# A change to a kernel

A Trainium2 kernel in Tile. Each change is traced through the code before it is run; then its result is given, and at the end why.

## The inputs

From the reference program:

~~~python
D_MODEL = 1024
BATCH = 1
SEQ = 512
DEPTH = 2
GRID_W = 64
CTX_LEN = 256
HEAD_DIM = 64
ROPE_THETA = 10000.0
Q_BLOCK = 128
RMS_EPS = 1e-6
H_A = 8
NOPE_A = 64
ROPE_A = 32
V_A = 64
Q_LORA = 384
KV_LORA = 256
H_B = 8
KV_B = 2
G_B = H_B // KV_B
AB_IN = Q_LORA + KV_LORA + ROPE_A + H_B * HEAD_DIM + 2 * KV_B * HEAD_DIM
AB_OUT = H_A * V_A + H_B * HEAD_DIM
H_C = 16
WIN_R = 8
WIN_C = 16
C_WIDTH = H_C * HEAD_DIM
N_GROUPS = 4
EXPERTS_PER_GROUP = 8
N_EXPERTS = N_GROUPS * EXPERTS_PER_GROUP
TOP_K = 2
D_EXPERT = 512
MOE_BLOCK = 128
N_EVEN = (DEPTH + 1) // 2
N_ODD = DEPTH // 2
RET_HEADS = 4
RET_HEAD_DIM = 128
RET_CHUNK = 128
DSA_HEADS = 8
DSA_HEAD_DIM = 64
DSA_PATTERNS = ((128, 1), (512, 4), (2048, 16))
DSA_BLOCK = 128
T5_BUCKETS = 32
T5_MAX_DIST = 2048
MLSTM_HEADS = 4
MLSTM_HEAD_DIM = 256
MLSTM_CHUNK = 128
MLSTM_CONV = 4
D_FF = 2816
FFN_CONV = 3
LN_EPS = 1e-5
DEEPNORM_ALPHA = (2.0 * DEPTH) ** 0.25
DEEPNORM_BETA = (8.0 * DEPTH) ** -0.25
N_ODD_2 = DEPTH // 2
def setup_inputs(seed=0):
    out = dict(first_inputs(seed))
    for name, value in second_inputs(seed + 1).items():
        if name != "x":
            out[name + "_2"] = value
    return out
def setup_inputs(seed=0):
    import zlib
    import numpy as np
    out = dict(_drawn_inputs(seed))
    spreads = {}
    factors = {'norm_mix': 2.919,
     'mla_q_norm': 5.634,
     'mla_kv_norm': 3.095,
     'gqa_q_norm': 6.619,
     'gqa_k_norm': 6.248,
     'na_rpb': 8.0,
     'moe_b_rg': 8.0,
     'moe_b_re': 4.073,
     'rel_bias_2': 6.45,
     'odd_conv_w_2': 5.348,
     'ffn_conv_b_2': 8.0}
    for name, (base, spread) in spreads.items():
        noise = np.random.default_rng([zlib.crc32(name.encode()), seed]).standard_normal(out[name].shape)
        drawn = base * np.exp(spread * noise) if base else spread * noise
        out[name] = __import__('jax').numpy.asarray(drawn.astype(out[name].dtype))
    for name, factor in factors.items():
        out[name] = (out[name] * factor).astype(out[name].dtype)
    return out
~~~

## The kernel

This version passes the check below. Parts that the changes do not touch are left out, as marked.

~~~python
import math
from contextlib import ExitStack, contextmanager
import numpy as np
import concourse.bass as bass
from concourse import mybir
F32 = mybir.dt.float32
F32R = mybir.dt.float32r
BF = mybir.dt.bfloat16
I32 = mybir.dt.int32
U32 = mybir.dt.uint32
AF = mybir.ActivationFunctionType
ALU = mybir.AluOpType
AX = mybir.AxisListType
PSUM = bass.MemoryType.PSUM
DRAM = bass.MemoryType.DRAM
P = 128
D = 1024
S = 512
CTX = 256
GW = 64
GR = 8
NE = 32
DE = 512
DFF = 2816
EPS = 1e-6
LNE = 1e-5
ALPHA = (2.0 * 2) ** 0.25
# ... lines 28 to 33 stand in the diff
    return ap.bitcast(F32)
class Pinned:
    def __init__(self, tc, eng):
        self.tc, self.eng = tc, eng
    def __getattr__(self, name):
        fn = getattr(self.eng, name)
        def call(*a, **k):
            return self.tc.keep_in_program_order(fn(*a, **k))
        return call
class InOrder:
    def __init__(self, tc, nc):
# ... lines 45 to 49 left out
class Ker:
    def __init__(self, tc, I, C, out, es):
        self.tc, self.nc, self.I, self.C, self.out = tc, tc.nc, I, C, out
# ... lines 53 to 57 left out
        self.dr = es.enter_context(self.pool(name="dr", bufs=1, space=DRAM))
        self.xp = es.enter_context(self.pool(name="xp", bufs=1))
        self.ident = self.const("ident", [P, P])
# ... lines 61 to 74 left out
    def banks(self):
        if not self.p8:
            self.p8 = self.es.enter_context(self.pool(name="p8", bufs=8, space=PSUM))
        return self.p8
    def pool(self, **k):
        if k.get("space") is not DRAM:
            k["reuse_waits"] = "tile"
        return self.tc.tile_pool(**k)
    def pad(self, es, n, side=None):
        self.npad = getattr(self, "npad", 0) + 1
        es.enter_context(self.pool(name=f"pad{self.npad}", bufs=1, side=side)).tile([P, n // 4], F32, name="pad")
    def const(self, name, shape, pool=None, dt=F32, tag=None):
        t = (pool or self.cp).tile(shape, dt, name=f"c_{name}", tag=tag or f"c_{name}", bufs=1)
        self.nc.scalar.dma_start(t, self.C[name])
        return t
    def rows(self, pool, ap, n, tag, bufs=None, eng=None):
# ... lines 91 to 111 left out
    def wchunk(self, src, pool=None, new=False, raw=None):
        if self.pre and not new:
            return self.pre.pop(0)
        if raw is None:
            raw = self.wraw(src)
        w = (pool or self.hlp).tile([P, 2] + list(src.shape[1:]), F32R, name="wh", tag="wh")
        hi, lo = w[:, 0], w[:, 1]
        keep = self.tc.keep_in_program_order if new else (lambda i: i)
        keep(self.nc.scalar.copy(hi, raw))
        keep((self.lo_eng or self.nc.vector).tensor_sub(lo, raw, f(hi)))
        return hi, lo
# ... lines 123 to 137 left out
    def dense_t(self, feat, tiles, w, evac, ps, pool, loads=None):
        ws = {}
        pre, n = self.hlp, self.nh + len(self.pre)
        with ExitStack() as es:
# ... lines 142 to 147 left out
            late = len(self.pre) == 4
            chunks(0)
            if not late:
                chunks(4)
            self.tiles_t(feat, tiles, ws, evac, ps, pool, loads, late and (lambda: chunks(4)))
    def tiles_t(self, feat, tiles, ws, evac, ps, pool, loads, more):
# ... lines 154 to 156 left out
        def half(t, c0):
            a = ps.tile([P, 512], F32, name="acc", tag="b")
            for k in range(8):
                hi, lo = ws[c0, k // 2 * 2]
                self.mm3(a, h[t][0][:, k, :], h[t][1][:, k, :], hi[:, k % 2, :], lo[:, k % 2, :], k == 0, k == 7)
            evac(t, c0, 512, a)
        tiles = list(tiles)
# ... lines 164 to 166 left out
        for grp in [tiles[:2]] + [[t] for t in tiles[2:]]:
# ... lines 168 to 171 left out
            if more:
                more()
                more = None
# ... lines 175 to 177 left out
    def warm(self, ps, src, n):
        a = ps.tile([P, 512], F32, name="warm", tag="b")
        for _ in range(n):
            self.tc.keep_in_program_order(self.nc.tensor.matmul(a, self.ident, src, start=True, stop=True))
    def split(self, hi, lo, src):
        self.nc.scalar.copy(hi, src)
        self.nc.vector.tensor_sub(lo, src, f(hi))
    def mm3(self, ps, ah, al, bh, bl, first, last):
        mm = self.nc.tensor.matmul
        mm(ps, ah, bh, start=first, stop=False)
        mm(ps, ah, bl, start=False, stop=False)
        mm(ps, al, bh, start=False, stop=last)
    def dense_s(self, hh, hl, tiles, w, K, groups, evac, ps, ck=2, lead=None, fill=()):
        KT = K // P
        fill = iter(fill)
        late = []
        def done(*a):
            late.append(evac(*a))
            while len(late) > 1:
                r = late.pop(0)
                if r:
                    r()
        for gi, grp in enumerate(groups):
            if not (lead and gi == 0):
                acc = {(c0, t): ps.tile([P, 512], F32, name="acc", tag="b") for (c0, n) in grp for t in tiles}
            def part(c0, n, t, k0, hi, lo):
                for k in range(hi.shape[1]):
                    kk = k0 + k
                    self.mm3(acc[c0, t][:, :n], hh[:, kk, t * P:(t + 1) * P], hl[:, kk, t * P:(t + 1) * P],
                             hi[:, k, :], lo[:, k, :], kk == 0, kk == KT - 1)
            def load(c0, n, k0, kn):
                return self.wchunk(w[k0 * P:(k0 + kn) * P, c0:c0 + n].rearrange("(k p) f -> p k f", p=P))
            if lead and gi == 0:
                ws = [(c0, n, k0, *load(c0, n, k0, min(ck, KT - k0))) for (c0, n) in grp for k0 in range(0, KT, ck)]
                acc = {}
                for t in tiles:
                    lead(t)
                    for (c0, n) in grp:
                        acc[c0, t] = ps.tile([P, 512], F32, name="acc", tag="b")
                        for (c1, n, k0, hi, lo) in ws:
                            if c1 == c0:
                                part(c0, n, t, k0, hi, lo)
                        done(t, c0, n, acc[c0, t][:, :n])
                continue
            for k0 in range(0, KT, ck):
                kn = min(ck, KT - k0)
                ws = []
                for (c0, n) in grp:
                    hi, lo = load(c0, n, k0, kn)
                    ws.append((c0, n, hi, lo))
                    if k0 + kn < KT:
                        for t in tiles:
                            part(c0, n, t, k0, hi, lo)
                        next(fill, lambda: None)()
                if k0 + kn == KT:
                    for t in tiles:
                        for (c0, n, hi, lo) in ws:
                            part(c0, n, t, k0, hi, lo)
                            done(t, c0, n, acc[c0, t][:, :n])
        if late[0]:
            late[0]()
    def dense_w(self, hh, hl, segs, w, K, cols, evac, ps, lead=0, part=None, step=None):
        KT = K // P
# ... lines 241 to 243 left out
        def prod(a, ws, at):
            for k in range(KT):
                self.mm3(a, ws[0][:, k, :], ws[1][:, k, :], at(hh[:, k]), at(hl[:, k]), k == 0, k == KT - 1)
# ... lines 247 to 260 left out
    def rstd(self, dst, src, inv_n, eps):
        nc = self.nc
        nc.scalar.activation(dst, src, AF.Sqrt, bias=self.eps[eps], scale=inv_n)
        nc.vector.reciprocal(dst, dst)
    def to_feat(self, src, hh, hl, t, ps, nk=8, k0=0, perm=None):
# ... lines 266 to 277 left out
        nc.scalar.activation(h if junk is None else junk, x, AF.Square, accum_out=ss)
# ... lines 279 to 293 left out
    def ada(self):
        nc = self.nc
        I = self.I
# ... lines 297 to 303 left out
    def ada_block(self, l, b, ap, ps, tag="b"):
        for p in self.ada_pieces(l, b, ap, ps, tag):
            p()
    def ada_pieces(self, l, b, ap, ps, tag, keep=None):
# ... lines 308 to 310 left out
        def tile(k):
            if k == 0:
                g["a"] = ps.tile([P, 512], F32, name="ad", tag=tag, bufs=3 if tag == "pt" else None)
                g["b"] = ap.tile([P, 512], F32, name="adab", tag="adab", bufs=1)
                nc.gpsimd.memset(g["b"], 0.0)
                for who in range(2):
                    nc.gpsimd.dma_start(self.quarters(g["b"], who), self.I["b_ada"][l, c0:c0 + 2048].rearrange("(j n) -> j n", j=4))
            for half in range(2):
                raw = self.wraw(self.I["w_ada"][l, k * P:(k + 1) * P, c0 + half * 1024:c0 + half * 1024 + 1024])
                for q in range(2):
                    j = half * 2 + q
                    nc.tensor.matmul(g["a"][j * 32:j * 32 + 32, :], self.ada_c[:, k, :], raw[:, q * 512:q * 512 + 512],
                                     start=k == 0, stop=k == 7)
            if k == 7:
                nc.vector.tensor_add(g["b"], g["b"], g["a"])
                if keep is not None:
                    keep.append(g["b"])
                    return
                for who in range(2):
                    nc.gpsimd.dma_start(self.mod[l, who, c0:c0 + 2048].rearrange("(j n) -> j n", j=4), self.quarters(g["b"], who))
# ... lines 331 to 333 left out
    def mod_rows(self, pool, l, who, i, tag, bufs=None, eng=None):
# ... lines 335 to 353 left out
    def spread2(self, pool, src, ps, tag, r0=0):
# ... lines 355 to 392 left out
    def attend(self, pool, pss, ps, groups, width, qw, fill=(), perm=None, pbufs=8, obufs=1, tbufs=3, ahead=1, sw=1024, sign=1.0):
        nc = self.nc
        fill = iter(fill)
# ... lines 396 to 435 left out
        for gi in range(len(groups) + ahead):
# ... lines 437 to 442 left out
            na, nb, i, j = len(a), len(b), 0, 0
# ... lines 444 to 467 left out
        self.nc.vector.tensor_reduce(nm, s, AX.X, ALU.max, negate=True)
    def mixer_ab(self, xO, begin=None):
        nc, tc, I = self.nc, self.tc, self.I
        NT = 6
        R = range(NT)
# ... lines 473 to 475 left out
        with ExitStack() as eo:
# ... lines 477 to 480 left out
            ea, ec = ExitStack(), ExitStack()
# ... lines 482 to 485 left out
            with ExitStack() as e3:
# ... lines 487 to 536 left out
                def evac(t, c0, n, acc):
                    dst = pA[:, t, c0:c0 + n] if c0 < 672 else pB[:, t, c0 - 672:c0 - 672 + n]
# ... lines 539 to 556 left out
                def latent(t):
                    for g0, gn in ((0, 3), (3, 2)):
# ... lines 559 to 561 left out
                        tmp = pc.tile([P, 3, P], F32, name="tmp", tag="tmp", bufs=2)
# ... lines 563 to 565 left out
                self.dense_s(hh, hl, R, I["ab_w_in"][0], D, [[(672, 384)], [(1056, 384)]], evac, ps,
                             fill=[lambda t=t: latent(t) for t in R])
# ... lines 568 to 602 left out
            with ExitStack() as e3:
# ... lines 604 to 687 left out
                early, late, ada = [], [], []
                tables = [self.rpb_tables(pp), self.dil_bias(pp, lambda: ps.tile([P, 512], F32, name="pt", tag="pt", bufs=3))]
                for t in R:
                    early += prep(t)
                    late += heads(t)
# ... lines 693 to 699 left out
                for i, p in enumerate(late):
                    steps[36 + i * 12 // len(late)].append(p)
# ... lines 702 to 707 left out
            sc = begin() if begin else None
            with ExitStack() as e1:
                pp = e1.enter_context(self.pool(name="abp", bufs=1))
                ps = e1.enter_context(self.pool(name="abps6", bufs=3, space=PSUM))
                self.pad(e1, 192, "right")
                self.weights(e1, 8, 0, "right")
                G = []
                def loads():
# ... lines 716 to 721 left out
                    if sc:
                        sc["loads"]()
                self.dense_t(lambda t, hh, hl: self.split(hh, hl, OT[:, :, t * P:(t + 1) * P]), R, I["ab_w_out"][0],
                             self.resid(pp, xO, lambda t: G[t >= 2], sc), ps, pp, loads)
        return sc
    def resid(self, pool, xO, G, sc=None):
        nc = self.nc
        def evac(t, c0, n, acc):
            tmp = pool.tile([P, 512], F32, name="rtmp", tag="rtmp", bufs=2)
            nc.vector.tensor_mul(tmp[:, :n], acc, G(t)[:, c0:c0 + n])
            nc.vector.tensor_add(xO[:, t, c0:c0 + n], xO[:, t, c0:c0 + n], tmp[:, :n])
            if sc and c0 + n == D:
                sc["tile"](t)
        return evac
    def scores(self, es, l, xO, t0, nt, who_of):
        nc, tc, I = self.nc, self.tc, self.I
        v = nc.vector
        T = nt * P
# ... lines 740 to 743 left out
        ps = es.enter_context(self.pool(name=f"mps{l}", bufs=3, space=PSUM))
        pl = es.enter_context(self.pool(name=f"mpl{l}", bufs=1, space=PSUM))
        hD = self.dr.tile([T, D], F32, name=f"hD{l}")
# ... lines 747 to 753 left out
        E = pk.tile([P, 2, nt, NE], BF, name="E")
        cb = pk.tile([P, nt, NE], BF, name="cb")
        r = pk.tile([P, 2, nt], F32, name="r")
        tri, one = (ph.tile([P, P], BF, name=n) for n in ("tri", "one"))
        gt = ph.tile([P, 4, nt], F32, name="gt")
        gx = ph.tile([P, nt, 4], F32, name="gx")
        Rm = ph.tile([P, 2, nt, P], BF, name="Rm")
        wp = pk.tile([P, 2, nt, 3], BF, name="wp")
        K = dict(E=E, cb=cb, r=r, wp=wp)
        C = {}
        def loads():
# ... lines 765 to 769 left out
            for w in who[::-1]:
                for i, x in enumerate(AB[w]):
                    nc.sync.dma_start(x, self.mod[l, w, (4 - i) * D:(5 - i) * D].partition_broadcast(P))
                v.scalar_tensor_tensor(AB[w][0], AB[w][0], 1.0, gn, ALU.add, ALU.mult)
            K["aid"] = self.const(f"aid{nt}", [P, 2, nt, 2], pk)
            C["desc"] = self.const("desc32", [P, NE], ph)
            C["iota"] = self.const("iota128", [P, P], ph)
            trf = self.const("tri", [P, P], ph)
            v.tensor_copy(tri, trf)
            nc.gpsimd.memset(one, 1.0)
        def tile(t):
            w = who_of(t)
            h = ph.tile([P, D], F32, name="mh", tag="mh", bufs=2)
            self.rms_mod_by(xO[:, t0 + t, :], AB[w][0], AB[w][1], h, hTs[t % 2].rearrange("p k t -> p (k t)"), 8)
            nc.scalar.dma_start(hD[t * P:(t + 1) * P, :], h)
            if t == nt - 1:
                self.warm(ps, xO[:, t0, 0:512], 5)
            hT = hTs[t % 2]
            for g in range(2):
                pt = ps.tile([P, 512], F32, name="pt", tag="b")
                for k in range(4):
                    nc.tensor.transpose(pt[:, k * P:(k + 1) * P], h[:, (g * 4 + k) * P:(g * 4 + k + 1) * P], self.ident)
                (nc.vector.tensor_copy if g else nc.scalar.copy)(
                    hT[:, g * 4:g * 4 + 4, :], pt.rearrange("p (k t) -> p k t", t=P))
            for k in range(8):
                nc.tensor.matmul(lgp[:, t, :], hT[:, k, :], wr[:, k, :], start=k == 0, stop=k == 7)
            if t == nt - 1:
                self.warm(ps, xO[:, t0, 0:512], 2)
            if t in ends:
                pick(ends[t], t + 1)
        ends = {nt - 3: 0, nt - 1: nt - 2}
        def pick(a, b):
# ... lines 802 to 804 left out
            def b3(ap, m):
                return ap.unsqueeze(2).broadcast_to([P, n, m])
            def row(ap, m):
                return ap.unsqueeze(1).broadcast_to([P, n, m])
# ... lines 809 to 812 left out
            v.reduce_max(gm, gl, axis=AX.X)
            def first_max(e, vals, mx, m):
# ... lines 815 to 817 left out
                v.reduce_max(x, e, axis=AX.X)
# ... lines 819 to 822 left out
            v.tensor_scalar(pen, og, -1.0, -NEG, ALU.add, ALU.mult)
            em = T3("em", NE)
            v.tensor_add(em.rearrange("p t (g e) -> p t g e", e=8), el.rearrange("p t (g e) -> p t g e", e=8),
                         pen.unsqueeze(3).broadcast_to([P, n, 4, 8]))
            v.reduce_max(m1, em, axis=AX.X)
            E0, E1 = E[:, 0, a:b], E[:, 1, a:b]
            first_max(E0, em, m1, NE)
            W = [self.marks(ph, E0, K["aid"][:, 0, a:b])]
            v.scalar_tensor_tensor(em, E0, 2 * NEG, em, ALU.mult, ALU.add)
            v.reduce_max(m2, em, axis=AX.X)
            first_max(E1, em, m2, NE)
            W.append(self.marks(ph, E1, K["aid"][:, 1, a:b]))
# ... lines 835 to 837 left out
            for t in range(a, b):
                for u in range(t):
                    nc.tensor.matmul(rv[:, t - a, :], one, cb[:, u, :], start=u == 0, stop=False)
                nc.tensor.matmul(rv[:, t - a, :], tri, cb[:, t, :], start=t == 0, stop=True)
            for k, e in enumerate((E0, E1)):
                tmp = T3("rtm", NE)
                v.tensor_mul(tmp, e, rv)
                v.reduce_sum(r[:, k, a:b], tmp, axis=AX.X)
                self.ranked(Rm[:, k, a:b], r[:, k, a:b], C["iota"])
                self.lists(sl, Rm[:, k, a:b], W[k], a == 0 and k == 0, b == nt and k == 1)
            v.tensor_sub(gx[:, a:b], gl, b3(gm, 4))
        def weights(wl):
# ... lines 850 to 853 left out
            keep(v.reduce_sum(gs, gx, axis=AX.X))
            keep(v.tensor_sub(m2, m2, m1))
            nc.scalar.activation(m2, m2, AF.Exp)
            v.scalar_tensor_tensor(gs, m2, 1.0, gs, ALU.add, ALU.mult)
# ... lines 858 to 860 left out
            for i in range(3):
                v.tensor_copy(wp[:, :, :, i], w)
                if i < 2:
                    v.tensor_sub(w, w, wp[:, :, :, i])
            sw = ps.tile([P, 512], F32, name="swp", tag="b")[:, :NE]
            for k in range(2):
                self.lists(sw, Rm[:, k], self.marks(ph, E[:, k], wp[:, k]), k == 0, k == 1)
                if k == 0:
                    self.warm(ps, xO[:, t0, 0:512], 1)
            v.tensor_copy(wl, sw)
        return dict(K=K, hD=hD, es=es, keep=keep, loads=loads, tile=tile, weights=weights, sl=sl)
    def marks(self, pool, sel, val):
        n, m, c = sel.shape[1], sel.shape[2], val.shape[2]
        W = pool.tile([P, n, c, m], BF, name="Wm", tag=f"Wm{n}{c}{m}", bufs=2 if n * c < 12 or m < NE else 1)
        (self.nc.vector if c > 2 else self.nc.gpsimd).tensor_tensor(W, sel.unsqueeze(2).broadcast_to([P, n, c, m]),
                                     val.unsqueeze(3).broadcast_to([P, n, c, m]), ALU.mult)
        return W
    def ranked(self, R, r, iota):
        n = r.shape[1]
        self.nc.vector.tensor_tensor(R, iota.unsqueeze(1).broadcast_to([P, n, P]), r.unsqueeze(2).broadcast_to([P, n, P]),
                                     ALU.is_equal)
    def lists(self, acc, R, W, first, last):
        n, c = W.shape[1], W.shape[2]
        for t in range(n):
            for i in range(c):
                self.nc.tensor.matmul(acc, R[:, t, :], W[:, t, i, :], start=first and t + i == 0,
                                      stop=last and (t, i) == (n - 1, c - 1))
    def places(self, acc, tix):
        self.nc.vector.tensor_scalar(tix, acc, BIG, None, ALU.add)
        self.nc.vector.tensor_scalar(tix, tix, 1, None, ALU.arith_shift_right)
    def both(self, dst, src, ps, off=None, ctx=None):
        n = src.shape[1]
        d = ps.tile([P, 512], F32, name="bth", tag="b")[:, :2 * n].rearrange("p (h n) -> p h n", h=2)
        for h in range(2):
            for r in (0, 64):
                self.nc.tensor.matmul(d[r:r + 64, h], self.ident[:, h * 64:h * 64 + 64], src, start=True, stop=True)
        if off is None:
            self.nc.vector.tensor_copy(dst, d)
        else:
            self.nc.vector.tensor_scalar(dst, d, 2.0, off, ALU.mult, ALU.add)
            if ctx is not None:
                self.nc.vector.tensor_scalar(ctx, d, 2.0 * CTX - BIG, None, ALU.is_lt)
    def moe(self, l, xO, t0, nt, who_of, sc=None, then=()):
        nc, tc, I = self.nc, self.tc, self.I
        T = nt * P
        if sc is None:
            sc = self.scores(ExitStack(), l, xO, t0, nt, who_of)
            sc["loads"]()
            for t in range(nt):
                sc["tile"](t)
        hD = sc["hD"]
        Y = self.dr.tile([2 * T, D], F32, name=f"Y{l}")
        tix = self.cp.tile([P, NE + NOB], I32, name="tix", tag="tix")
        eid = self.cp.tile([P, NOB + 1], I32, name="eid", tag="eid")
        with ExitStack() as e1:
            self.ahead(e1, MRING, first=8 if l else 0)
            pw = e1.enter_context(self.pool(name=f"mw{l}", bufs=1))
            wl = pw.tile([P, 2, NE + NOB], F32, name="wl")
            idx = pw.tile([P, 2, NE + NOB], I32, name="idx")
# ... lines 920 to 925 stand in the diff
                self.places(sc["sl"], tix[:, :NE])
                nc.vector.tensor_copy(slf, sc["sl"])
                sc["weights"](wlf)
# ... lines 929 to 935 stand in the diff
            ws = sorted({who_of(t) for t in range(nt)}, reverse=True)
            src = self.rows_of(pg, [self.mod[l, w, 5 * D:6 * D] for w in ws] + ([I["norm_final"]] if l else []), "gsrc")
            def gains():
                if l:
# ... lines 940 to 946 stand in the diff
                self.gain = self.spread2(px, src, ps, "gain", 0 if l else 8)
                if l == 0:
                    self.dgain = self.spread2(px, src, ps, "dgain")
                    nc.vector.tensor_sub(self.dgain, self.dgain, self.gain)
            xo = xg[NE % 3]
            slots = idx[:, :, NE:NE + 1], (wl[:, :, NE:NE + 1], None if l else ctx[:, :, NE:NE + 1]), Y, T, px, ps
            def overflow():
                nov = nc.values_load(eid[0:1, NOB:NOB + 1], min_val=0, max_val=NOB)
                ev = nc.sync.value_load(eid[0:1, 0:1], min_val=0, max_val=NE - 1)
                self.n = RING - 1
                with tc.If(nov > 0):
                    w = self.ex_load_w(l, ev)
# ... lines 959 to 965 stand in the diff
            gains()
            self.n = RING + 11
            with tc.If(nov > 1):
                with tc.For_i(1, nov, 1):
                    for a, w0 in ((tix, NE), (idx[:, 0], NE), (idx[:, 1], NE), (eid, 0), (wl[:, 0], NE), (wl[:, 1], NE),
                                  *([] if l else [(ctx[:, 0], NE), (ctx[:, 1], NE)])):
                        sh = px.tile([P, NOB - 1], a.dtype, name="sh", tag="sh")
                        nc.vector.tensor_copy(sh, a[:, w0 + 1:w0 + NOB])
                        nc.vector.tensor_copy(a[:, w0:w0 + NOB - 1], sh)
                    self.ex_load(tix[:, NE:NE + 1], xo, hD, T)
                    ev = nc.sync.value_load(eid[0:1, 0:1], min_val=0, max_val=NE - 1)
                    self.ex_block(self.ex_load_w(l, ev), xo, slots, px, ps)
        def finish(es, ps):
            es.enter_context(e3)
            py = es.enter_context(self.pool(name=f"my{l}", bufs=4, side="right"))
            y = {}
            if l:
                self.spare = lambda: pg.tile([P, D], F32, name="xg2", tag="xg2")
            def load(t):
                y[t] = py.tile([P, 2, D], F32, name="yp", tag="yp")
                self.nc.sync.dma_start(y[t], Y[2 * t * P:2 * (t + 1) * P, :].rearrange("(p k) d -> p k d", k=2))
            def add(t):
                a, x = y[t][:, 0, :], xO[:, t0 + t, :]
                self.nc.vector.tensor_add(a, a, y[t][:, 1, :])
                self.nc.vector.tensor_add(x, x, a)
# ... lines 991 to 1004 stand in the diff
            cn = ps.tile([P, 512], F32, name="cnp", tag="b")
# ... lines 1006 to 1012 stand in the diff
            v.tensor_scalar(nb, nb, -1.0, 0.0, ALU.add, ALU.max)
            nbw = T2("nbw", P, BF, NE)
            v.tensor_copy(nbw, nb.broadcast_to([NE, P]))
            tri2 = T2("tri2", 2 * NE, BF, NE)
            v.tensor_copy(tri2[:, 0:NE], tri[:NE, :NE])
            v.tensor_add(tri2[:, NE:], tri[:NE, :NE], self.ident[:NE, :NE])
            t_["nbw"], t_["tri2"] = nbw, tri2
        def blocks():
            asc = t_["iota"][:, :NOB]
            oc = ps.tile([P, 512], F32, name="ocp", tag="b")
            nc.tensor.matmul(oc[:, :2 * NE], t_["nbw"], t_["tri2"], start=True, stop=True)
            ov = T2("ov", 2 * NE)
            v.tensor_copy(ov, oc[:, :2 * NE])
            ge = px.tile([P, NOB, NE], F32, name="ge", tag="ge", bufs=1)
            v.tensor_tensor(ge, ov[:, NE:].unsqueeze(1).broadcast_to([P, NOB, NE]),
                            asc.unsqueeze(2).broadcast_to([P, NOB, NE]), ALU.is_le)
            ef = T2("ef", NOB)
# ... lines 1030 to 1042 stand in the diff
                v.tensor_copy(bl, ii)
                v.scalar_tensor_tensor(rm, bl, float(-P), hi, ALU.mult, ALU.add)
                v.tensor_scalar(neg, hi, 0.0, -1000.0, ALU.is_lt, ALU.mult)
                v.tensor_add(bl, bl, og)
                v.tensor_add(bl, bl, neg)
                W2 = px.tile([P, nt, NOB], F32, name="W2", tag="W2", bufs=1)
                v.tensor_tensor(W2, asc.unsqueeze(1).broadcast_to([P, nt, NOB]), bl.unsqueeze(2).broadcast_to([P, nt, NOB]),
                                ALU.is_equal)
                R2 = px.tile([P, nt, P], BF, name="R2", tag=f"R2{k}", bufs=1)
                self.ranked(R2, rm, t_["iota"])
                t_[k] = R2, [self.marks(px, W2, val[:, k]) for val in (K["aid"], K["wp"])]
        def fill():
            so, sw = (ps.tile([P, 512], F32, name=n, tag="b")[:, :NOB] for n in ("sop", "swp"))
            for k in range(2):
                for acc, W in zip((so, sw), t_[k][1]):
                    self.lists(acc, t_[k][0], W, k == 0, k == 1)
            self.places(so, tix[:, NE:])
            for dst, acc, o in ((idx, so, off), (wl, sw, None)):
# ... lines 1061 to 1067 stand in the diff
    def ex_w(self, name, l, e):
        w = self.I[name]
        return w[l, e] if isinstance(e, int) else w[l, bass.ds(e, 1)].rearrange("o a b -> (o a) b")
    def ex_load_w(self, l, e):
        gu = [self.ex_w(n, l, e).rearrange("(p k) f -> p k f", p=P) for n in ("moe_w_gate", "moe_w_up")]
        d = self.ex_w("moe_w_down", l, e)
        gu = [[self.wraw(w[:, k:k + 2, :]) for w in gu] for k in (0, 2, 4, 6)]
# ... lines 1075 to 1082 stand in the diff
                c = (g * 4 + k) * P
                self.tc.keep_in_program_order(self.nc.tensor.transpose(pt[:, k * P:(k + 1) * P], xg[:, c:c + P], self.ident))
            (self.nc.vector.tensor_copy if g else self.nc.scalar.copy)(x[:, g * 4:g * 4 + 4, :], pt.rearrange("p (k t) -> p k t", t=P))
        return x
    def ex_in(self, a, w, x, h, ks):
        for k in ks:
            for j in range(2):
                self.mmo(a[j * 64:j * 64 + 64, :], x[:, k, h * 64:h * 64 + 64], w[0][k // 2][j][:, k % 2, :], start=k == 0, stop=k == 7)
    def ex_act(self, a, px):
        sg = px.tile([P, DE], F32, name="sg", tag="sg")
        for c in (slice(0, 256), slice(256, 512)):
            self.nc.scalar.activation(sg[64:, c], a[:64, c], AF.Silu)
            self.nc.vector.tensor_mul(sg[64:, c], sg[64:, c], a[64:, c])
        return sg
    def ex_out(self, w, sg, h, idx, wl, Y, T, px, ps):
        nc = self.nc
        pt = ps.tile([P, 512], F32, name="pt", tag="b")
        at = px.tile([P, 4, 64], F32, name="aT", tag="aT")
        for k in range(4):
            self.tc.keep_in_program_order(
                nc.tensor.transpose(pt[:, k * 64:k * 64 + 64], sg[64:, k * P:(k + 1) * P], self.ident[64:, 64:]))
        nc.vector.tensor_copy(at, pt[:, :256].rearrange("p (k t) -> p k t", k=4))
        acc = ps.tile([P, 512], F32, name="ea", tag="b")
        for k in range(4):
            for c in range(2):
                self.mmo(acc[c * 64:c * 64 + 64, :], at[:, k, :], w[1][k][:, c * 512:c * 512 + 512], start=k == 0, stop=k == 3)
        y = px.tile([P, 512], F32, name="ey", tag="ey")
        wl, ctx = wl
        gain = self.gain
        if ctx is not None:
            gain = y
            self.tc.keep_in_program_order(
                nc.vector.scalar_tensor_tensor(y, self.dgain, ctx[:, h], self.gain, ALU.mult, ALU.add))
        nc.vector.scalar_tensor_tensor(y, acc, wl[:, h], gain, ALU.mult, ALU.mult)
        nc.gpsimd.indirect_dma_start(Y.rearrange("t (h d) -> (t h) d", h=2), bass.IndirectOffsetOnAxis(ap=idx[:, h], axis=0), y, None,
                                     bounds_check=4 * T - 1, oob_is_err=False)
    def ex_rest(self, w, x, sg, out, px, ps):
        a = ps.tile([P, 512], F32, name="ea", tag="b")
        self.ex_in(a, w, x, 1, range(8))
# ... lines 1122 to 1134 stand in the diff
                self.ex_load(tix[:, e + 2:e + 3], xg[(e + 2) % 3], hD, T)
            if e + 1 < NE:
                w1 = self.ex_load_w(l, e + 1)
            else:
                over = overflow()
            self.ex_in(a, w, x, 0, range(2, 5))
            if e + 1 < NE:
                x1 = self.ex_x(xg[(e + 1) % 3], px, ps)
            self.ex_in(a, w, x, 0, range(5, 8))
            sg = self.ex_act(a, px)
# ... lines 1145 to 1167 stand in the diff
        nc = self.nc
        self.U = U = self.dr.tile([2, 8, 16, 504], F32, name="U")
        rp = pool.tile([P, 8, 31], F32, name="rp")
        for r in range(8):
            nc.sync.dma_start(rp[r * 16:(r + 1) * 16], self.I["na_rpb"][0, :, 7 - r:15 - r, :])
        def write():
            for m, (a, b) in enumerate(((-8, 8), (-15, 16))):
                u = pool.tile([P, 63, 8], F32, name="u", tag="u", bufs=2)
                nc.gpsimd.memset(u, -NEG)
                nc.vector.tensor_scalar(u[:, a + 31:b + 31, :], rp[:, :, a + 15:b + 15].rearrange("p r c -> p c r"), -1.0, None, ALU.mult)
                nc.gpsimd.dma_start(U[m].rearrange("r h j -> (r h) j"), u.rearrange("p c r -> p (c r)"))
# ... lines 1179 to 1188 left out
    def mixer_na(self, xO, begin=None, finish=None):
        nc, tc, I = self.nc, self.tc, self.I
# ... lines 1191 to 1199 left out
        with ExitStack() as e1:
            ph = e1.enter_context(self.pool(name="nah", bufs=1))
            OB = ph.tile([P, 4, 512], F32, name="naO")
            OA = xO[:, 0:2, :].rearrange("p a (b n) -> p (a b) n", n=512)
            with ExitStack() as e2:
# ... lines 1205 to 1208 left out
                flip = self.const("flipc", [P, P], pp)
                vs, bank = {}, [None]
                def values(g, tiles):
                    kw = {}
                    def one(t):
# ... lines 1214 to 1218 left out
                        for k in range(8):
                            hi, lo = kw["w"][k // 4]
                            self.mm3(a[:, :256], hh[:, k, t * P:(t + 1) * P], hl[:, k, t * P:(t + 1) * P],
                                     hi[:, k % 4, :], lo[:, k % 4, :], k == 0, k == 7)
                        (self.nc.scalar.copy if t % 2 else self.nc.vector.tensor_copy)(vs[g][:, t, :], a[:, :256])
                    return [lambda t=t: one(t) for t in tiles]
                with ExitStack() as e3:
                    ps = e3.enter_context(self.pool(name="naps", bufs=8, space=PSUM))
                    nA, parts, sel = self.nmod
                    load, add = finish(e3, ps) if finish else (None, None)
                    pn = e3.enter_context(self.pool(name="nan", bufs=1, side="right"))
                    with self.pinned():
                        self.table(AF.Sqrt)
                        for t in range(4 if add else 0):
# ... lines 1233 to 1243 left out
                        def scale(t):
                            self.nc.vector.reciprocal(ss[t], ss[t])
                            self.nc.vector.scalar_tensor_tensor(hs[t], xO[:, t, :], ss[t], A[1 if t < 2 else 0], ALU.mult, ALU.mult)
                        def turn(t, g):
# ... lines 1248 to 1250 left out
                            for k in range(g, g + 4):
                                o = pt[:, (k - g) * P:(k - g + 1) * P]
                                self.nc.tensor.matmul(o, parts, sel[:, 16 * w + k:16 * w + k + 1].broadcast_to([96, P]), start=True, stop=False)
                                self.nc.tensor.matmul(o, hs[t][:, k * P:(k + 1) * P], self.ident, start=False, stop=True)
# ... lines 1255 to 1257 left out
                        for t in range(NT + 2):
                            if add and t < NT:
                                junk[t] = add(t)
                                if 0 < t < 3:
                                    load(t + 3)
                            if add and t == 0:
# ... lines 1264 to 1279 left out
                pss = e2.enter_context(self.pool(name="nas", bufs=2, space=PSUM))
                ps = e2.enter_context(self.pool(name="naps3", bufs=1, space=PSUM))
# ... lines 1282 to 1313 left out
                def table(hg):
# ... lines 1315 to 1317 left out
                    def gl(m, c0, c1, kw, n, dst):
                        u = U[m, 0, hg, 0:1]
                        src = bass.AP(u.tensor, u.offset + (16 + kw + c0) * 8, [[8, c1 - c0], [16 * 504, 8], [1, n]])
                        nc.scalar.dma_start(t[c0 * 8:c1 * 8, dst:dst + n], src)
# ... lines 1322 to 1327 left out
                def group(hg, half):
                    e, i = hg // 2, hg % 2
                    main = 64 * i
                    def unit(qt):
# ... lines 1332 to 1334 left out
                        def score(s, nm):
# ... lines 1336 to 1338 left out
                            for dst, c0, n in ((b, 0, 256), (b + 256, 256 + kl[0] * P, nl)):
                                for j, q in enumerate((h, l)):
                                    nc.tensor.matmul(s[:, dst:dst + n], q[:, qt * P:(qt + 1) * P], k[:, c0:c0 + n],
                                                     start=j == 0, stop=j == 1)
                            mc = self.sm.tile([P, 1], F32, name="mc")
                            nc.vector.tensor_reduce(mc, s[:, b:b + 256], AX.X, ALU.min)
# ... lines 1345 to 1351 left out
                    def col(k):
                        def at(u):
                            kl = KEYS[half * 2 + u]
                            return 256 + kl.index(k) * P if k in kl else 512
                        return at
                    def val(t):
                        return lambda: vs[hg // 4][:, t, (hg % 4) * 64:(hg % 4) * 64 + 64]
                    return dict(units=[unit(half * 2), unit(half * 2 + 1)], main=main, out=out, n=640,
                                keys=[(lambda u, k=k: k * P, val(k)) for k in range(2)] +
                                     [(col(k), val(2 + k)) for k in range(half, half + 3)])
                for p in project(0):
                    p()
                fill = []
                for e in range(8):
# ... lines 1366 to 1369 left out
                    fill += ps_ + [None] * (8 - len(ps_))
                self.attend(pg, pss, ps, [group(hg, half) for hg in range(16) for half in range(2)], 640, 256, fill,
                            perm=flip, ahead=2, sign=-1.0)
            sc = begin() if begin else None
            with ExitStack() as e2:
# ... lines 1375 to 1377 left out
                ps = e2.enter_context(self.pool(name="naps4", bufs=3, space=PSUM))
                G = []
                def loads():
                    G.append(self.mod_rows(po, 1, 0, 2, "gl", eng=nc.sync))
                    if sc:
                        sc["loads"]()
# ... lines 1384 to 1386 left out
                self.dense_t(feat2, range(4), I["na_w_out"][0], self.resid(po, xO[:, 2:6, :], lambda t: G[0], sc), ps, po, loads)
        return sc
    def final_norm(self, es, xO, hh, hl, ps, finish):
        nc, tc = self.nc, self.tc
        xD = self.dr.tile([S, D], F32, name="xD")
        load, add = finish(es, ps)
# ... lines 1393 to 1399 left out
        def scale(t):
# ... lines 1401 to 1403 left out
            dst = xD.rearrange("(r c) d -> c r d", c=GW)[t * 16:(t + 1) * 16]
# ... lines 1405 to 1464 left out
    def even_mixer(self, xO, normed=False, finish=None):
        nc, tc, I = self.nc, self.tc, self.I
        w = I["even_w_in_2"][0]
        Bd = self.Bd
        with ExitStack() as e1:
            OT = xO[:, 4:6, :].rearrange("p a (b n) -> p (a b) n", n=512)
            with ExitStack() as e2:
# ... lines 1472 to 1479 left out
                with ExitStack() as e3:
# ... lines 1481 to 1487 left out
                    def evr(t, c0, n, a):
                        av = a.rearrange("p (h d) -> p h d", d=P)
                        r = ph.tile([P, 4, P], F32, name="rr", tag="rr", bufs=2)
                        tm = ph.tile([P, 4, 64], F32, name="rm", tag="rm", bufs=2)
# ... lines 1492 to 1498 left out
                        tm = ph.tile([P, 4, 64], F32, name="rm", tag="rm", bufs=2)
                        nc.vector.tensor_mul(tm, x2, cb)
                        nc.vector.tensor_add(r[:, :, 64:128], r[:, :, 64:128], tm)
                        def flip():
# ... lines 1503 to 1505 left out
                            dst = qr if c0 == 0 else kr
# ... lines 1507 to 1565 left out
                with ExitStack() as e3:
# ... lines 1567 to 1618 left out
                    fill = [[] for _ in range(32)]
# ... lines 1620 to 1652 left out
    def conv_ffn(self, l, xO, dst=None):
        nc, tc, I = self.nc, self.tc, self.I
# ... lines 1655 to 1703 left out
    def odd_mixer(self, xO):
        nc, tc, I = self.nc, self.tc, self.I
        w = I["odd_w_in_2"][0]
        v_ = nc.vector
        with ExitStack() as e1:
# ... lines 1709 to 1711 left out
            with ExitStack() as e2:
# ... lines 1713 to 1802 left out
                with ExitStack() as e3:
# ... lines 1804 to 1807 left out
                    for h in range(4):
                        a = ps.tile([P, 512], F32, name="nb", tag="b")
                        nc.tensor.matmul(a, selh[:, h, :], nM, start=True, stop=True)
                        nb = pt_.tile([P, 512], F32, name="nbs", tag="nbs")
                        nc.scalar.copy(nb, a)
                        pT = pt_.tile([P, 4, 512], F32, name="pmT", tag="pmT")
                        for jt in range(4):
                            n = 512 - jt * P
                            E = pt_.tile([P, 512], F32, name="E", tag="E", bufs=3)
# ... lines 1817 to 1841 left out
    def program(self, stop):
# ... lines 1843 to 1848 left out
        def fin(finish, nt):
            with ExitStack() as es:
                load, add = finish(es, es.enter_context(self.pool(name="tfs", bufs=8, space=PSUM)))
# ... lines 1852 to 1905 left out
        sc = self.mixer_ab(xO, lambda: self.scores(ExitStack(), *to0))
# ... lines 1907 to 1911 left out
        sc = self.mixer_na(xO, lambda: self.scores(ExitStack(), *to1), finish)
# ... lines 1913 to 1917 left out
def consts():
# ... lines 1919 to 1921 left out
    tok = np.arange(S)
# ... lines 1923 to 1931 left out
    for nt in (4, 6):
# ... lines 1933 to 1936 left out
    c["iota128"] = np.tile(np.arange(P, dtype=f4), (P, 1))
# ... lines 1938 to 1950 left out
    mult = (n <= 128) * 1.0 + (n % 4 == 0) + (n % 16 == 0)
# ... lines 1952 to 1968 left out
def build(tc, I, C, out, stop=None):
    with ExitStack() as es:
        K = Ker(tc, I, C, out, es)
        K.program(stop)
def kernel(**inputs):
# ... lines 1974 to 1977 left out
    arrays, I, C = {}, {}, {}
    for group, dst, src in (("in", I, layout(inputs)), ("const", C, consts())):
        for name, a in src.items():
            key = f"{group}_{name}_dram"
            arrays[key] = a
            dst[name] = nc.dram_tensor(key, a.shape, mybir.dt.from_np(a.dtype), kind="ExternalInput").ap()
# ... lines 1984 to 1988 left out
~~~

## The check

Each version is built for the chip and then run in the instruction-level simulator with its race detector on. The run must end, and the outputs must be finite and agree with the reference within bounds. A version can fail by a data race, a semaphore race, a deadlock, NaN or inf, wrong values, a read of memory that it has not written, or a refusal by the build. The simulator fills memory that was never written with NaN and refuses most reads of bytes that still belong to an earlier tile. Tile gives a tile its slot at its first write; tiles of one tag take their slots in the order in which the code first writes them, while other ready work may be reordered; a deadlock over slots is found when the kernel is built.

## Change 1, to the kernel above

~~~diff
--- before.py
+++ after.py
@@ -28,6 +28,7 @@
 BIG = 65536.0
 NEG = -1.0e30
 NOB = 12
+TWO = 3
 RING = 4
 MRING = 28
 def f(ap):
@@ -920,6 +921,8 @@
             slf, wlf = (pw.tile([P, NE], F32, name=n) for n in ("slf", "wlf"))
             off = pw.tile([P, 1], F32, name="off")
             ctx = None if l else pw.tile([P, 2, NE + NOB], F32, name="ctx")
+            two = dict(tix=pw.tile([P, NE], I32, name="tix2"), idx=pw.tile([P, 2, NE], I32, name="idx2"),
+                       wl=pw.tile([P, 2, NE], F32, name="wl2"), ctx=None if l else pw.tile([P, 2, NE], F32, name="ctx2"))
             for h in range(2):
                 nc.gpsimd.memset(off[h * 64:h * 64 + 64], 2 * BIG + h)
             with sc["es"]:
@@ -929,7 +932,7 @@
             e3 = sc["keep"]
             pg = e3.enter_context(self.pool(name=f"mg{l}", bufs=1, side="right"))
             px = e1.enter_context(self.pool(name=f"mx{l}", bufs=2, side="right"))
-            ps = e1.enter_context(self.pool(name=f"mqs{l}", bufs=8, space=PSUM))
+            ps = e1.enter_context(self.pool(name=f"mqs{l}", bufs=6, space=PSUM))
             xg = [pg.tile([P, D], F32, name=f"xg{i}", tag=f"xg{i}") for i in range(3)]
             for g in xg:
                 nc.gpsimd.memset(g, 0.0)
@@ -940,7 +943,7 @@
                     self.gfin = self.spread(pg, src, 8, ps, "xg1")
                 else:
                     self.nA = {w: self.spread(pg, self.nmod[0], 16 * w + 8, ps, f"xg{i}") for i, w in enumerate(ws)}
-            past = self.past(nt, sc["K"], idx, tix, wl, eid, px, ps, off, ctx)
+            past = self.past(nt, sc["K"], idx, tix, wl, eid, px, ps, off, ctx, two)
             def first():
                 self.both(idx[:, :, :NE], slf, ps, off, None if l else ctx[:, :, :NE])
                 self.both(wl[:, :, :NE], wlf, ps)
@@ -959,7 +962,7 @@
                 self.n = -1
                 self.raws = [self.wraw(s) for s in then]
                 return nov, w
-            nov, w = self.experts(l, tix, idx, wl, ctx, xg, hD, Y, T, px, ps,
+            nov, w = self.experts(l, tix, idx, wl, ctx, two, xg, hD, Y, T, px, ps,
                                   [first] + past + ([] if l else [self.shift_scale]), overflow)
             with tc.If(nov > 0):
                 self.ex_block(w, xo, slots, px, ps, nc.values_load(tix[64:65, NE:NE + 1], min_val=0, max_val=int(BIG)))
@@ -991,14 +994,28 @@
                 return y[t][:, 1, :]
             return load, add
         return finish
-    def past(self, nt, K, idx, tix, wl, eid, px, ps, off, ctx):
+    def past(self, nt, K, idx, tix, wl, eid, px, ps, off, ctx, two):
         nc = self.nc
         v = nc.vector
         def T2(name, n, dt=F32, p=P):
             return px.tile([p, n], dt, name=name, tag=name, bufs=1)
         t_ = {}
+        def second():
+            t_["iota"], t_["tri"] = self.const("iota128", [P, P], px), self.const("tri", [P, P], px)
+            so, sw = (ps.tile([P, 512], F32, name=n, tag="b")[:, :NE] for n in ("so2", "sw2"))
+            for k in range(2):
+                rm = T2(f"rm{k}", nt)
+                v.tensor_scalar(rm, K["r"][:, k], float(-P), None, ALU.add)
+                R2 = px.tile([P, nt, P], BF, name="R2", tag=f"R2{k}", bufs=1)
+                self.ranked(R2, rm, t_["iota"])
+                for acc, val in ((so, K["aid"]), (sw, K["wp"])):
+                    self.lists(acc, R2, self.marks(px, K["E"][:, k], val[:, k]), k == 0, k == 1)
+            self.places(so, two["tix"])
+            for dst, acc, o in ((two["idx"], so, off), (two["wl"], sw, None)):
+                t = T2("ovs2", NE)
+                v.tensor_copy(t, acc)
+                self.both(dst, t, ps, o, two["ctx"] if o is not None else None)
         def count():
-            t_["iota"], t_["tri"] = self.const("iota128", [P, P], px), self.const("tri", [P, P], px)
             tri = t_["tri"]
             one = T2("one", 1, BF)
             v.memset(one, 1.0)
@@ -1006,7 +1023,9 @@
             for t in range(nt):
                 nc.tensor.matmul(cn[:NE, 0:1], K["cb"][:, t, :], one, start=t == 0, stop=t == nt - 1)
             nb, nbi = T2("nb", 1, F32, NE), T2("nbi", 1, I32, NE)
-            v.tensor_scalar(nb, cn[:NE, 0:1], float(P - 1), None, ALU.add)
+            v.reduce_sum(nb, self.ident[:NE, TWO:NE], axis=AX.X)
+            v.scalar_tensor_tensor(nb, nb, float(-P), cn[:NE, 0:1], ALU.mult, ALU.add)
+            v.tensor_scalar(nb, nb, float(P - 1), None, ALU.add)
             v.tensor_copy(nbi, nb)
             v.tensor_scalar(nbi, nbi, 7, None, ALU.arith_shift_right)
             v.tensor_copy(nb, nbi)
@@ -1030,13 +1049,19 @@
             v.reduce_sum(ef, ge, axis=AX.X)
             v.tensor_scalar(eid[:, :NOB], ef, float(NE - 1), None, ALU.min)
             v.tensor_copy(eid[:, NOB:NOB + 1], ov[:, 2 * NE - 1:2 * NE])
+            late = T2("late", NE)
+            v.tensor_scalar(late, t_["iota"][:, :NE], float(TWO), None, ALU.is_ge)
             for k in range(2):
+                tmp = px.tile([P, nt, NE], F32, name="ptmp", tag="ptmp", bufs=1)
+                hi, bl, rm, neg = (T2(f"{n}{k}", nt) for n in ("hi", "bl", "rm", "ng"))
+                v.tensor_mul(tmp, K["E"][:, k], late.unsqueeze(1).broadcast_to([P, nt, NE]))
+                v.reduce_sum(hi, tmp, axis=AX.X)
+                v.tensor_scalar(hi, hi, 1.0, float(-P), ALU.add, ALU.mult)
+                v.tensor_add(hi, hi, K["r"][:, k])
                 tmp = px.tile([P, nt, NE], F32, name="ptmp", tag="ptmp", bufs=1)
                 v.tensor_mul(tmp, K["E"][:, k], ov[:, :NE].unsqueeze(1).broadcast_to([P, nt, NE]))
                 og = T2(f"os{k}", nt)
                 v.reduce_sum(og, tmp, axis=AX.X)
-                hi, bl, rm, neg = (T2(f"{n}{k}", nt) for n in ("hi", "bl", "rm", "ng"))
-                v.tensor_scalar(hi, K["r"][:, k], float(-P), None, ALU.add)
                 ii = T2(f"ii{k}", nt, I32)
                 v.tensor_copy(ii, hi)
                 v.tensor_scalar(ii, ii, 7, None, ALU.arith_shift_right)
@@ -1061,7 +1086,7 @@
                 t = T2("ovs", NOB)
                 v.tensor_copy(t, acc)
                 self.both(dst[:, :, NE:], t, ps, o, ctx[:, :, NE:] if ctx is not None and o is not None else None)
-        return [count, blocks, fill]
+        return [second, count, blocks, fill]
     def ex_load(self, tix, xg, hD, T):
         self.nc.gpsimd.indirect_dma_start(xg, None, hD, bass.IndirectOffsetOnAxis(ap=tix, axis=0),
                                           bounds_check=T - 1, oob_is_err=False)
@@ -1075,8 +1100,9 @@
         return gu, [self.wraw(d[k * P:(k + 1) * P, :]) for k in range(4)]
     def mmo(self, *a, **k):
         self.tc.keep_in_program_order(self.nc.tensor.matmul(*a, **k))
-    def ex_x(self, xg, px, ps):
-        x = px.tile([P, 8, P], F32, name="xT", tag="xT")
+    def ex_x(self, xg, px, ps, x=None):
+        if x is None:
+            x = px.tile([P, 8, P], F32, name="xT", tag="xT")
         for g in range(2):
             pt = ps.tile([P, 512], F32, name="pt", tag="b")
             for k in range(4):
@@ -1122,13 +1148,13 @@
         sg2 = self.ex_act(a, px)
         self.ex_out(w, sg, 0, *out)
         self.ex_out(w, sg2, 1, *out)
-    def experts(self, l, tix, idx, wl, ctx, xg, hD, Y, T, px, ps, past, overflow):
+    def experts(self, l, tix, idx, wl, ctx, two, xg, hD, Y, T, px, ps, past, overflow):
         nc = self.nc
         for e in range(2):
             self.ex_load(tix[:, e:e + 1], xg[e % 3], hD, T)
         x = self.ex_x(xg[0], px, ps)
         w = self.ex_load_w(l, 0)
-        a = ps.tile([P, 512], F32, name="ea", tag="b")
+        a = ps.tile([P, 512], F32, name="ea", tag="ea", bufs=2)
         self.ex_in(a, w, x, 0, range(2))
         for e in range(NE):
             if e + 2 <= NE:
@@ -1145,23 +1171,32 @@
             if e < len(past):
                 past[e]()
             if e + 1 < NE:
-                a = ps.tile([P, 512], F32, name="ea", tag="b")
+                a = ps.tile([P, 512], F32, name="ea", tag="ea", bufs=2)
                 self.ex_in(a, w1, x1, 0, range(2))
             out = idx[:, :, e:e + 1], (wl[:, :, e:e + 1], None if l else ctx[:, :, e:e + 1]), Y, T, px, ps
             more = nc.values_load(tix[64:65, e:e + 1], min_val=0, max_val=int(BIG))
-            self.ex_arms(more, w, x, sg, out, px, ps)
+            def second():
+                tok = two["tix"][:, e:e + 1]
+                with self.tc.If(nc.values_load(tok[0:1], min_val=0, max_val=int(BIG)) < T):
+                    self.ex_load(tok, xg[e % 3], hD, T)
+                    at = [q if q is None else q[:, :, e:e + 1] for q in (two["idx"], two["wl"], two["ctx"])]
+                    self.ex_block(w, xg[e % 3], (at[0], at[1:], Y, T, px, ps), px, ps,
+                                  nc.values_load(tok[64:65], min_val=0, max_val=int(BIG)), x)
+            self.ex_arms(more, w, x, sg, out, px, ps, second if e >= TWO else None)
             w, x = w1, x1
         return over
-    def ex_block(self, w, xg, out, px, ps, more=None):
-        x = self.ex_x(xg, px, ps)
+    def ex_block(self, w, xg, out, px, ps, more=None, x=None):
+        x = self.ex_x(xg, px, ps, x)
         a = ps.tile([P, 512], F32, name="ea", tag="b")
         self.ex_in(a, w, x, 0, range(8))
         self.ex_arms(more, w, x, self.ex_act(a, px), out, px, ps)
-    def ex_arms(self, more, w, x, sg, out, px, ps):
+    def ex_arms(self, more, w, x, sg, out, px, ps, then=None):
         if more is None:
             return self.ex_rest(w, x, sg, out, px, ps)
         with self.tc.If(more < out[3]) as many:
             self.ex_rest(w, x, sg, out, px, ps)
+            if then:
+                then()
         with many.Else():
             self.ex_out(w, sg, 0, *out)
     def rpb_tables(self, pool):
~~~

### Trace

1. The diff, hunk by hunk.
- Constant `TWO = 3`.
- `moe`: new dict `two` in pool `pw`: `tix2` [P, 32] I32, `idx2` [P, 2, 32] I32, `wl2` and `ctx2` [P, 2, 32] F32.
- PSUM pool `mqs{l}`: `bufs` 8 to 6.
- `past` and `experts` receive `two`.
- `past`: new step `second`, taking over the `iota128` and `tri` loads; PSUM `so2`, `sw2` (tag `b`); SBUF tags `rm{k}`, `R2{k}`, `ovs2`, `Wm…`; writes `two`.
- `count`: `nb` loses 128 for experts 3 to 31.
- `blocks`: new tile `late`, a second `ptmp` tile per k, `hi` is r−128 or r−256.
- `past` returns four steps.
- `ex_x` may write into a given `x`.
- `experts`: `a` moves to PSUM tag `ea`, `bufs=2`; a nested `tc.If` reloads `xg[e % 3]` and runs `ex_block` on `w` and `x`.
- `ex_block` and `ex_arms` gain `x` and `then`.

2. PSUM space. Tag `b` has 6 banks and tag `ea` has 2, total 8. The Trainium skill, "PSUM — Partial Sum Buffer", gives 8 banks per partition. The pool held 8 before, so the total fits exactly.

3. Do six `b` slots suffice? `ex_rest` holds `a`, then `pt` and `acc` for h=0, then `pt` and `acc` for h=1: five tiles. With `then`, the outer arm adds `ex_x`'s two `pt`, `ex_block`'s `a`, and five more in the inner `ex_rest`. Each of these is last read before the nested work needs a later slot: `ex_block`'s `a` is consumed by `ex_act` ahead of the inner `If`. In `second` of `past`, `so`, `sw` and `bth` take at most three banks at once. The prefetched `a`, which lives across the `If`, now sits in `ea`: trip e holds a(e), read by `ex_act` before the `If`, and a(e+1). Two slots carry that.

4. Slots of `xT` (pool `px`, 2 slots). At trip e both x(e) and x1 are live. The nested `ex_block` passes `x`, so no third tile is requested. The overwrite of x follows the matmuls of `ex_rest` that read it, on the same tile, which Tile orders. `sg`: outer `sg` and `sg2` take both slots; the nested `ex_act` needs one more. `sg2` is born and read inside the arm by `ex_out(w, sg2, 1, …)`, so its slot frees. The inner `ex_rest` then needs another `sg2` while the nested `sg` is live. The other slot belongs to the outer `sg`, allocated before `If(more < out[3])` and read in both arms, including `with many.Else(): self.ex_out(w, sg, 0, *out)`.

5. Following that count. Tiles of tag `sg` in write order for e ≥ 3: S0 (outer, before the `If`), S1 (outer `ex_rest`), S2 (nested `ex_block`), S3 (inner `ex_rest`). S2 can take S1's slot. S3 is written at `sg2 = self.ex_act(a, px)`, before `self.ex_out(w, sg, 0, *out)` reads S2, so S2 is still held. S3 therefore needs S0's slot. A tile's release depends on all of its accessors. S0's accessors include the transposes in the `Else` arm, which is traced after the whole taken arm. The release of S0 can then stand only after the `If`/`Else` pair, while S3's first write stands inside it.

6. Can S3 wait for S2 instead? Both `ex_out` transposes are wrapped in `keep_in_program_order`. S3's writers are `nc.scalar.activation` and `tensor_mul`, not pinned. S2's readers are the four transposes of inner `ex_out(h=0)`, which come on TensorE after the pinned `ex_in` matmuls of h=1 and need only S2 and a `pt` bank. They do not depend on S3. However, S2 is itself written before the inner `If` and read in the inner `Else`, so its release also falls after the inner pair. Both slots are held by tiles that outlive the inner `If`, and S3 is written within it. In the passing code an arm sees only one held `sg` and one free slot. The line that creates `px` is printed with `bufs=2`, and `ex_act` gives `tag="sg"` with no `bufs` override. Finding: three tiles of tag `sg` must coexist in two slots, from trip e=3 onward (e ≥ `TWO`), at build time whatever the routing data.

7. Who writes `two` before its first read? The step list is `[first, second, count, blocks, fill]`, with `shift_scale` for l=0. `second` runs at e=1, and `two` is first read at e=3. `iota` and `tri` are loaded at e=1 and used from e=1 to e=3. `eid` is written at e=3 and `fill` runs at e=4, well before `overflow()` at e=31. All 32 columns of `two` are written by `places` and `both`.

8. Tags reused in `past`. `rm{k}` and `R2{k}` have one slot; those of `second` are read at e=1 and freed before `blocks` at e=3. Each `ptmp` is read by its `reduce_sum` before the next is written. `marks` with c=2, nt=6 has n·c=12 and m=32, so one slot; it is consumed by `lists` before k=1. The two accumulations `so` and `sw` are separate PSUM tiles, hence separate banks, each opened with `start` at k=0.

9. Arithmetic. `ident[:32, 3:32]` summed gives 1 for rows 3 to 31. For expert 5 with 200 tokens: (200−128+127)>>7 = 1, minus 1, gives 0 overflow blocks; ranks 128 to 199 go to `second`. With 50 tokens: 49>>7 = 0, −1 clamps to 0. With 0 tokens: −1>>7 = −1, clamps to 0. With 300 tokens: 299>>7 = 2, one block; `hi` = r−256 covers ranks 256 to 299. For expert 1, `late` = 0, `hi` = r−128 as before. `two` entries for experts 0 to 2 are never used. A token of rank 128 implies slot 64 is filled, so the outer arm is taken. The values agree.

10. `xg[e % 3]` reload. Its contents were transposed into x at trip e−1. At e=30 `ex_load(tix[:, 32:33], xg[32 % 3])` fills `xg[2]`, which is `xo`. Trip 30 reloads `xg[0]`, trip 31 reloads `xg[1]`, trip 29 reloads `xg[2]` before that load. `xo` survives.

11. Weights `w` are read later inside the arm while `w1` is loaded. `wraw` and `ahead` are left out, so the ring depth is not judged. `MRING = 28` exceeds the 24 chunks of two experts (4·2 + 4 = 12 each).

12. SBUF growth: `pw` gains 128 + 3·256 bytes; the new `Wm` tags are at most 6·3·32·2 = 1152 bytes each. The total cannot be formed from the printed lines.

13. Weighing. PSUM count, index arithmetic and first writes all close. The `sg` tag does not: S0 and S2 are each read in an `Else` arm and stay held, and S3 has no slot inside the inner arm. The author removed the same pressure for `xT` and `ea` but left `sg` at two. This is independent of schedule and data and would be met during the build, ahead of any possible race in the nested DMA or space shortage. The forecast is a slot deadlock.

Verdict before the run: it deadlocks (chance of passing: 30 in 100).

### Result

The version deadlocked.

~~~text
DeadlockException: Deadlock detected!
Tile sg_6780 (needed by I-6733, BassTileConditionalBlock from kernel.py::1180) is waiting for a slot of tag 'sg' (without tag= or offset=, a tile's tag is its name) of pool 'mx0' (bufs=2); only 1 of that tag's slots is held (by sg_6558), but this control-flow block can't start until as many are free as its body uses.
If the tiles on a line above must be live at the same time, raise bufs= for their tag or give some of them another tag.
  line 2020, in kernel: with _tile.TileContext(nc) as tc:
~~~

## Trying a fix

Steps 4 to 6 found it: `sg_6558` is the outer `sg`, held for the `Else` arm; line 1180 is the nested `If`, whose body needs two more tiles of the two-slot tag `sg`. The nested tile needs its own home; tag `ge` is idle after `blocks`.

~~~diff
--- before.py
+++ after.py
@@ -1115,6 +1115,6 @@
             for j in range(2):
                 self.mmo(a[j * 64:j * 64 + 64, :], x[:, k, h * 64:h * 64 + 64], w[0][k // 2][j][:, k % 2, :], start=k == 0, stop=k == 7)
-    def ex_act(self, a, px):
-        sg = px.tile([P, DE], F32, name="sg", tag="sg")
+    def ex_act(self, a, px, tag="sg", bufs=None):
+        sg = px.tile([P, DE], F32, name="sg", tag=tag, bufs=bufs)
         for c in (slice(0, 256), slice(256, 512)):
             self.nc.scalar.activation(sg[64:, c], a[:64, c], AF.Silu)
@@ -1187,8 +1187,9 @@
         return over
     def ex_block(self, w, xg, out, px, ps, more=None, x=None):
+        kw = {} if x is None else dict(tag="ge", bufs=1)
         x = self.ex_x(xg, px, ps, x)
         a = ps.tile([P, 512], F32, name="ea", tag="b")
         self.ex_in(a, w, x, 0, range(8))
-        self.ex_arms(more, w, x, self.ex_act(a, px), out, px, ps)
+        self.ex_arms(more, w, x, self.ex_act(a, px, **kw), out, px, ps)
     def ex_arms(self, more, w, x, sg, out, px, ps, then=None):
         if more is None:
~~~

The nested block then asks for one `sg` slot, and one is free once the outer `sg2` is read. Tag `ge` has one slot; its only other tile is read by `reduce_sum` at e=3, before the nested block in program order. Its slot grows from 1536 to 2048 bytes, 512 more, against 2048 for a third `sg` slot. The SBUF total, the left-out weight ring and races hidden behind the deadlock remain open. Chance of passing: 62 in 100.

The patched version was refused by the build.

~~~text
ValueError: Not enough space for pool "mx0" with 33.9375 kb per partition, max_allocated=0 in MemoryType.SB. There was 33.84375 kb per partition left
  Pool allocated at kernel.py:934
  line 2022, in kernel: build(tc, I, C, out)
  line 2006, in build: with ExitStack() as es:
~~~

### A second try, on top of the first

The first try's patch fell short on space: the build refuses pool `mx0` before any slot check is reported, so the `sg` cure is untested. The message gives 33.9375 kb asked and 33.84375 kb left, 96 bytes short. The patch grew tag `ge` from 12·32·4 = 1536 bytes to the 512·4 = 2048 bytes of the nested `sg`, 512 more; without it 33.4375 kb fits. A repair must give back at least 96 bytes. In `blocks`, `ge` is last read by `v.reduce_sum(ef, ge, axis=AX.X)`, before any `ptmp` is written, and every `ptmp` is read by its own `reduce_sum` before the next one. Both `ptmp` requests can therefore use the slot of `ge`. That returns 6·32·4 = 768 bytes for l=0, and 4·32·4 = 512 where nt is 4.

~~~diff
--- before.py
+++ after.py
@@ -1053,5 +1053,5 @@
             v.tensor_scalar(late, t_["iota"][:, :NE], float(TWO), None, ALU.is_ge)
             for k in range(2):
-                tmp = px.tile([P, nt, NE], F32, name="ptmp", tag="ptmp", bufs=1)
+                tmp = px.tile([P, nt, NE], F32, name="ptmp", tag="ge", bufs=1)
                 hi, bl, rm, neg = (T2(f"{n}{k}", nt) for n in ("hi", "bl", "rm", "ng"))
                 v.tensor_mul(tmp, K["E"][:, k], late.unsqueeze(1).broadcast_to([P, nt, NE]))
@@ -1059,5 +1059,5 @@
                 v.tensor_scalar(hi, hi, 1.0, float(-P), ALU.add, ALU.mult)
                 v.tensor_add(hi, hi, K["r"][:, k])
-                tmp = px.tile([P, nt, NE], F32, name="ptmp", tag="ptmp", bufs=1)
+                tmp = px.tile([P, nt, NE], F32, name="ptmp", tag="ge", bufs=1)
                 v.tensor_mul(tmp, K["E"][:, k], ov[:, :NE].unsqueeze(1).broadcast_to([P, nt, NE]))
                 og = T2(f"os{k}", nt)
~~~

Pool `mx0` comes to 33.9375 − 0.75 = 33.1875 kb, under the 33.84375 kb left; for nt=4 the sum equals that of the unrepaired change. Tag `ge` serves `ge`, four `ptmp` tiles, then one nested `sg` a trip, never two live at once. The nested block asks for one `sg` slot beside the held outer one. What can still fail is hidden so far: slots of the weight ring or of tag `b`, or a race in the nested arms. Chance of passing: 66 in 100.

The patched version passed the check.

The run confirms that one `sg` slot suffices for the nested block, since its own `sg` lives in `ge`, and that `mx0` fits. The patch cures the fault for the check and keeps the change whole. It gives up some freedom: `ge`, the `ptmp` tiles and each trip's nested `sg` take turns in one slot. Only both tries' hunks together were shown to pass; the patched version was not run on a chip.

## Why change 1 failed

The deciding rule is in the message: this control-flow block, the nested `If`, can't start until as many slots of tag `sg` are free as its body uses. A tile that the outer `Else` arm still reads cannot be given back inside the other arm. Before the change that arm needed one slot, for `sg2`, and one was free.

The second fault came with the first patch. A tag's slot is as large as its largest tile, and a pool must fit as a whole. Slots can be shared without more space only by tiles whose lives do not overlap.

On a chip. The build stops while the instructions are being ordered, so no program exists and nothing reaches a chip.

The trace in hindsight. Step 4 opened the count, step 5 followed it and step 6 decided it. The message shows the stall earlier than step 5 placed it, at the entry of the `If` in `second`, but the count is the same.

Step 12 formed no total. The first try's refusal supplies the missing one: without its 512 bytes, pool `mx0` needs 33.4375 kb of 33.84375 kb, so that pool, in the change as written, fitted with 0.40625 kb to spare. Step 13 was wrong to put the deadlock ahead of a space shortage: that refusal came inside `build`, while the deadlock was reported for the `with` line of the `TileContext`, whose exit does the scheduling. A shortage in `mx0` would have been reported first. A third `sg` slot of 2048 bytes would not have fitted without giving space back elsewhere.

Step 11 rested on left-out `wraw` and `ahead`. The patched version keeps the `two` tiles, the 6 + 2 PSUM banks, the index arithmetic and the late read of `w`, so those doubts close for the simulator only on the arms that this run's routing took; a chip is not run.

To carry over. When a change nests work inside a `tc.If` arm, count for each pool tag the tiles that stay held across each nested block without being used in it; where there are any, add all the tiles of that tag that the block's body uses, nested arms included, and compare that sum with `bufs`. When a repair moves a tile to another tag, recount the pool's bytes as well, since the largest tile sets the slot's size.
